# A change to a kernel

A Trainium2 kernel in Tile. Each change is traced through the code before it is run; then its result is given, and at the end why.

## The inputs

From the reference program:

~~~python
D_MODEL = 2048
BATCH = 1
SEQ = 512
DEPTH = 1
N_MIXERS = 4
PLE_DIM = 256
EPS = 1e-6
BLOCK = 128
SWA_HEADS = 32
SWA_KV_HEADS = 4
SWA_HEAD_DIM = 64
SWA_GROUP = SWA_HEADS // SWA_KV_HEADS
SWA_WIDTH = SWA_HEADS * SWA_HEAD_DIM
SWA_KV_WIDTH = SWA_KV_HEADS * SWA_HEAD_DIM
WINDOW = 128
REL_BUCKETS = 32
REL_MAX_DIST = 128
CONV_WIDTH = D_MODEL
CONV_TAPS = 3
SSM_WIDTH = D_MODEL
SSM_GROUP = 16
SSM_STATE = 64
SSM_GROUPS = SSM_WIDTH // SSM_GROUP
DT_MIN = 1e-3
DT_MAX = 1e-1
FOX_HEADS = 32
FOX_HEAD_DIM = 64
FOX_WIDTH = FOX_HEADS * FOX_HEAD_DIM
kernel_name = 'hybrid_swa_conv_s5_fox_trunk'
~~~

The reference program's inputs, by name, type and shape:

~~~text
x: float32 [1, 512, 2048]
p: float32 [1, 1, 512, 256]
norm_g: float32 [1, 2048]
final_g: float32 [2048]
rel_bias: float32 [32, 32]
swa_w_in: float32 [1, 2048, 4608]
swa_w_out: float32 [1, 2048, 2048]
swa_sinks: float32 [1, 32]
conv_w_in: float32 [0, 2048, 8192]
conv_kernel: float32 [0, 3, 2048]
conv_w_out: float32 [0, 2048, 2048]
ssm_w_in: float32 [0, 2048, 4096]
ssm_lam_re: float32 [0, 128, 64]
ssm_lam_im: float32 [0, 128, 64]
ssm_log_dt: float32 [0, 128]
ssm_b_re: float32 [0, 128, 64, 16]
ssm_b_im: float32 [0, 128, 64, 16]
ssm_c_re: float32 [0, 128, 16, 64]
ssm_c_im: float32 [0, 128, 16, 64]
ssm_d: float32 [0, 2048]
ssm_w_glu: float32 [0, 2048, 4096]
ssm_b_glu: float32 [0, 4096]
ssm_w_out: float32 [0, 2048, 2048]
fox_w_in: float32 [0, 2048, 8192]
fox_w_fg: float32 [0, 2048, 32]
fox_b_fg: float32 [0, 32]
fox_w_out: float32 [0, 2048, 2048]
ple_proj: float32 [1, 256, 2048]
ple_norm: float32 [1, 2048]
ple_gate: float32 [1, 2048, 2048]
~~~

## The kernel

This version passes the check below. Parts that the changes do not touch are left out, as marked.

~~~python
from contextlib import ExitStack
from functools import partial as partial_of
import numpy as np
import concourse.bass as bass
import concourse.tile as tile
from concourse import mybir
from concourse.masks import make_identity
from concourse._compat import with_exitstack
F32 = mybir.dt.float32
F32R = mybir.dt.float32r
AF = mybir.ActivationFunctionType
ALU = mybir.AluOpType
AX = mybir.AxisListType
PSUM = bass.MemoryType.PSUM
D = 2048
S = 512
P = 128
KC = D // P
NB = S // P
HEADS = 32
KVH = 4
HD = 64
PAIRS = HEADS // 2
TWOS = PAIRS // 2
HB = P // 2
UNITS = S // HB
QB = P // 4
KEYS = P + QB
BUCKETS = 32
MAX_DIST = 128
WINDOW = 128
PLE = 256
EPS = 1e-6
MASKED = -3.0e38
TOEP = 384
WARM = 24
XW = S + 1 + 768
def bucket_of(dist):
    exact = BUCKETS // 2
    d = np.maximum(dist, 1).astype(np.float32)
    large = exact + (
        np.log(d / exact) / np.log(MAX_DIST / exact) * (BUCKETS - exact)
    ).astype(np.int32)
    large = np.minimum(large, BUCKETS - 1)
    return np.where(dist < exact, dist, large).astype(np.int32)
@with_exitstack
def trunk_kernel(ctx: ExitStack, tc: tile.TileContext, a: dict):
    nc = tc.nc
    def pool(name, bufs=1, **kw):
        return ctx.enter_context(tc.tile_pool(name=name, bufs=bufs, **kw))
# ... lines 51 to 54 left out
    others = {"s": banks_s.enter_context(tc.tile_pool(name="psum_s", bufs=2, space=PSUM))}
    pn = const.tile([P, KC], F32, name="pn")
# ... lines 57 to 60 left out
    more = mid.enter_context(tc.tile_pool(name="more", bufs=KC // 2))
    def quarter(name):
        return whole.tile([P, 4, S], F32, tag="quarter", name=name)
    def bank(name, tag):
        return others.get(tag, psum).tile([P, 512], F32, tag=tag, name=name)
    WE = 1024
    class Weights:
        def __init__(self, ahead):
            self.srcs, self.ahead, self.raw, self.made = [], ahead, [], []
            self.todo, self.asked, self.apart = [], 0, False
        def add(self, src):
            self.srcs.append(src)
        def load(self, upto):
            for i in range(len(self.raw), upto):
                self.raw.append(wpool.tile([P, WE], F32, tag="wraw", name=f"wraw{i}"))
                nc.sync.dma_start(self.raw[i], self.srcs[i])
        def _make(self, i):
            self.load(min(i + 2, len(self.srcs)))
            raw = self.raw[i]
            hi = wpool.tile([P, WE], F32R, tag="whi", name=f"whi{i}")
            lo = wpool.tile([P, WE], F32R, tag="wlo", name=f"wlo{i}")
            nc.scalar.copy(hi, raw)
            nc.vector.tensor_sub(lo, raw, hi.bitcast(F32))
            self.made.append(tuple(t.rearrange("p (k c) -> p k c", k=8) for t in (hi, lo)))
        def get(self, i):
            while self.asked <= min(i + self.ahead, len(self.srcs) - 1):
                self.todo.append(partial_of(self._make, self.asked))
                self.asked += 1
            while self.todo and not (self.apart and i < len(self.made)):
                self.todo.pop(0)()
            return self.made[i]
    W = Weights(ahead=2)
    def mm3(ps, sh, sl, mh, ml, first, last, more=False):
        nc.tensor.matmul(ps, sh, mh, start=first, stop=False, skip_group_check=more)
        nc.tensor.matmul(ps, sh, ml, start=False, stop=False, skip_group_check=more)
        nc.tensor.matmul(ps, sl, mh, start=False, stop=last, skip_group_check=more)
    sinkb = const.tile([P, TWOS], F32, name="sinkb")
    ident = const.tile([P, P], F32, name="ident")
    make_identity(nc, ident)
    warm = const.tile([P, 1], F32, tag="one", name="warm")
    nc.vector.memset(warm, 1.0)
    nc.scalar.activation(warm, warm, AF.Sqrt)
    ones = nc.const_aps.tensor(1.0, [P, P], mybir.dt.bfloat16)
    warm_ps = bank("warm_ps", "o")
    for _ in range(WARM):
        nc.tensor.matmul(warm_ps[:, :P], ones, ones, start=True, stop=True)
    xh, xl = [], []
    q_ps = {t: bank(f"qps{t}", "p") for t in range(2)}
    blank = quarter("blank")[:, 0, : P // 2]
    nc.vector.memset(blank, 0.0)
    zeros = blank.bitcast(mybir.dt.bfloat16)
    row_of_ones = nc.const_aps.tensor(1.0, [P, S], mybir.dt.bfloat16)
    for t in range(2):
        nc.tensor.matmul(q_ps[t], zeros, row_of_ones, start=True, stop=False, skip_group_check=True)
    kt_ps = [bank(f"ktps{t}", "s") for t in range(2)]
    v_ps = [bank(f"vps{t}", "ttoo"[t]) for t in range(NB)]
    rstd1 = const.tile([P, NB], F32, name="rstd1")
    ssq1 = const.tile([P, NB], F32, tag="sums", name="ssq1")
    def run(gen):
        for _ in gen:
            pass
    def rsqrt_mean(out, ssq, n, nm):
        w = out.shape[-1]
        of = nm if w == 1 else "r"
        ms, rt, y, t = (
            const.tile([P, 1 if w == 1 else NB], F32, tag=f"{v}_{of}", name=f"{v}_{nm}")[:, :w]
# ... lines 127 to 129 left out
        nc.scalar.activation(rt, ms, AF.Sqrt)
        yield
        nc.vector.reciprocal(y, rt)
        nc.vector.tensor_mul(t, y, y)
        nc.vector.tensor_mul(t, t, ms)
        nc.vector.tensor_scalar(t, t, -0.5, 1.5, op0=ALU.mult, op1=ALU.add)
        nc.vector.tensor_mul(out, y, t)
    q_at = {int(0.5 + 3.516 * (c // 2)) - 3 + c % 2: c for c in range(2, PAIRS)}
    kinds, g = [], 0
    for m in range(2 * PAIRS - 2):
        if m in q_at:
            kinds.append(("q", q_at[m]))
        else:
            kinds.append(("g", g))
# ... lines 144 to 147 left out
    kvq = mid.enter_context(tc.tile_pool(name="kvq", bufs=1))
    rb = kvq.tile([P, S], F32, name="rb")
    pre = ExitStack()
    start_pool = pre.enter_context(tc.tile_pool(name="start", bufs=3))
    front = ExitStack()
    for k in range(KC):
# ... lines 154 to 159 left out
        both = start_pool.tile([P, 2 * 768], F32R, tag="w0s", name=f"w0s{k}")
        high_at, low_at = {512: 0, 0: 256, 256: 512}, {256: 768, 0: 1024, 512: 1280}
        def part_of(at, c, n=256):
            return both[:, at[c] : at[c] + n]
        def two_of(at):
            return both[:, min(at[0], at[256]) : max(at[0], at[256]) + 256].rearrange("p (n c) -> p n c", n=2)
        half = S // 2
        xw = start_pool.tile([P, XW], F32, tag="xw", name=f"xw{k}")
        parts = {0: (0, 2 * half + 1, XW), 1: (0, 3 * half + 1, XW)}.get(k, (0, XW))
        for c0, c1 in zip(parts, parts[1:]):
            nc.sync.dma_start(xw[:, c0:c1], a["first"][k][:, c0:c1])
        xr = xw[:, : 2 * (2 * half + 1)].rearrange("p (n c) -> p n c", n=2)[:, :, :half]
        g1 = xw[:, half : half + 1]
        w_at = {512: half + 1, 0: 3 * half + 1, 256: 4 * half + 1}
        room = acts if k < KC // 2 else more
        h = room.tile([P, S], F32R, tag="ah", name=f"xh{k}")
        l = room.tile([P, S], F32R, tag="al", name=f"xl{k}")
        h2, l2 = (v.rearrange("p (n c) -> p n c", n=2) for v in (h, l))
        def high(n=slice(0, 2)):
            nc.scalar.mul(h2[:, n], xr[:, n], g1)
        def low(n=slice(0, 2)):
            nc.vector.scalar_tensor_tensor(
                out=l2[:, n], in0=xr[:, n], scalar=g1, in1=h2[:, n].bitcast(F32), op0=ALU.mult, op1=ALU.subtract
            )
        def weights(c, n, cast):
            src = xw[:, w_at[c] : w_at[c] + n]
            to, rest = part_of(high_at, c, n), part_of(low_at, c) if n == 256 else two_of(low_at)[:, ::-1]
            cast(to, src)
            if n > 256:
                src, to = src.rearrange("p (n c) -> p n c", n=2), two_of(high_at)
            nc.vector.tensor_sub(rest, src, to.bitcast(F32))
# ... lines 191 to 238 left out
        if 3 <= k < 3 + NB:
            t = k - 3
            xn = quarter(f"xn{t}").rearrange("p k t -> p (k t)")
            nc.sync.dma_start(xn, a["x"][t * P : (t + 1) * P, :])
            nc.scalar.activation(xn, xn, AF.Square, accum_out=ssq1[:, t : t + 1])
        if k == 9:
            run(rsqrt_mean(rstd1, ssq1, D, "r1"))
            rdram = tc.dram_tile([NB, P], F32, name="rdram")
            nc.gpsimd.dma_start(rdram.rearrange("t p -> p t"), rstd1)
            nc.gpsimd.dma_start(rb, rdram.rearrange("t p -> (t p)").partition_broadcast(P))
        if k == 10:
            for h in range(4):
                nc.sync.dma_start(sinkb[QB * h : QB * h + QB], a["sinks"][h].partition_broadcast(QB))
            nc.sync.dma_start(pn, a["ple_norm"])
    W.load(3)
    W.get(0)
    Q = {}
    def evac_q(c, ps, to=None):
        to = ps if to is None else to
        d, u = divmod(c, 2)
        if u == 0:
            Q[d] = kvq.tile([P, S // QB, 4, QB], F32R, tag="q", name=f"q{d}", bufs=2)
        halves = slice(0, 64), slice(64, 128)
        def scaled():
            nc.vector.scalar_tensor_tensor(out=to, in0=ps, scalar=HD ** -0.5, in1=rb, op0=ALU.mult, op1=ALU.mult)
        def split(low):
            for e in range(2):
                src = to[halves[e]].rearrange("p (s q) -> p s q", q=QB)
                hi, lo = Q[d][halves[e], :, 2 * u + e], Q[d][halves[1 - e], :, 2 * u + e]
                if low:
                    nc.vector.tensor_sub(lo, src, hi.bitcast(F32))
                else:
                    nc.scalar.copy(hi, src)
        return scaled, partial_of(split, False), partial_of(split, True)
    during = ExitStack()
# ... lines 274 to 276 left out
        )
    )
    misc = quarter("misc")
    first_q = [evac_q(c, q_ps[c], misc[:, 3 * c]) for c in range(2)]
    for part in (first_q[0][0], first_q[1][0], *first_q[0][1:], *first_q[1][1:]):
        part()
    kt = [kvq.tile([P, S], F32, name=f"kt{t}") for t in range(2)]
    K = {}
    def make_key(h):
        t, e = divmod(h, 2)
        k = K[h] = kvq.tile([P, S // QB, 2, QB], F32R, tag="k", name=f"k{h}", bufs=2)
        same = slice(64 * e, 64 * e + 64)
        def part(low):
            src = kt[t][same].rearrange("p (j k) -> p j k", k=QB)
            for o in (slice(0, 64), slice(64, 128)):
                if low:
                    nc.vector.tensor_sub(k[o, :, 1], src, k[same, :, 0].bitcast(F32))
                else:
                    nc.scalar.copy(k[o, :, 0], src)
        return partial_of(part, False), partial_of(part, True)
    heads = lambda v: v.rearrange("p (h d) -> p h d", h=KVH)
    V = [kvq.tile([P, KVH, 2, HD], F32R, name=f"V{t}") for t in range(NB)]
    def split(dst, v):
        return (
            lambda: nc.scalar.copy(dst[:, :, 0, :], heads(v)),
            lambda: nc.vector.tensor_sub(dst[:, :, 1, :], heads(v), dst[:, :, 0, :].bitcast(F32)),
        )
    nc.vector.tensor_mul(kt[0], kt_ps[0], rb)
    for part in make_key(0):
        part()
    nc.vector.tensor_mul(kt[1], kt_ps[1], rb)
    full = quarter("values").rearrange("p k (t c) -> p (k t) c", t=2)
    values = [full[:, t] for t in range(NB)]
# ... lines 310 to 331 left out
    spsum = mid.enter_context(tc.tile_pool(name="psum_w", bufs=1, space=PSUM))
    operands = mid.enter_context(tc.tile_pool(name="operands", bufs=1, reuse_waits="tile"))
    apool = mid.enter_context(tc.tile_pool(name="attn", bufs=1, reuse_waits="tile"))
    U, T, PT, O, gates, biases = {}, {}, {}, {}, {}, {}
    DV = operands.tile([P, NB - 1, 2, KVH * 2 * HD], F32R, name="DV")
    twice = operands.tile([P, KVH * 2 * HD], F32R, name="twice")
    def spread_first():
        src = V[0][:HB].rearrange("p h l d -> p (h l d)").bitcast(F32)
        for o in range(2):
            nc.sync.dma_start(twice[HB * o : HB * o + HB].bitcast(F32), src)
    diffs = {}
    def make_diff(n):
        if n == 1:
            diffs["all"] = quarter("diffs").rearrange("p k t -> p (k t)")
        w = KVH * HD
        v = values[0] if n == 3 else diffs["all"][:, 3 * S + (n - 1) * w : 3 * S + n * w]
        lower, upper = slice(0, HB), slice(HB, P)
        nc.gpsimd.tensor_sub(v[lower], values[n][lower], values[n - 1][lower])
        nc.gpsimd.tensor_sub(v[upper], values[n - 1][upper], values[n][upper])
        dst = diffs["all"][:, (n - 1) * S : n * S].bitcast(F32R)
        diffs[n] = split(dst.rearrange("p (h l d) -> p h l d", h=KVH, l=2), v)
    def spread_diff(n):
        src = diffs["all"][:, (n - 1) * S : n * S]
        for b in range(2):
            for o in range(2):
                nc.sync.dma_start(DV[HB * o : HB * o + HB, n - 1, b].bitcast(F32), src[HB * b : HB * b + HB])
    def first_chores(i, step):
        if step == 0 and i < NB - 1:
            make_diff(i + 1)
        if step == 0 and i == 1:
            spread_first()
        if step and 1 <= i < NB:
            diffs[i][step - 1]()
        if step == 2 and 1 <= i - 1 < NB:
            spread_diff(i - 1)
        if step and 1 <= i - 2 < NB:
            split(V[i - 2], values[i - 2])[step - 1]()
    def load_bias(d):
        biases[d] = apool.tile([P, KEYS], F32, tag="bias", name=f"bias{d}", bufs=2)
        for h in range(4):
            src = bass.AP(
                tensor=tdram.tensor, offset=tdram.offset + (4 * d + h) * TOEP + P - QB, ap=[[1, QB], [1, KEYS]]
            )
            nc.sync.dma_start(biases[d][QB * h : QB * h + QB], src)
    def scores(i):
        d, g = divmod(i, UNITS)
        if g == 4 and d + 1 < TWOS:
            load_bias(d + 1)
        of_keys = K[d // 2].rearrange("p j l k -> p (j l k)")
        s_ps = spsum.tile([P, 2, S], F32, tag="w", name=f"s{i}")
        number = [min(2 * g + u + 1, 5) * QB for u in range(2)]
        for u in range(2):
            first, n = max(2 * g + u - 4, 0), number[u]
            st = Q[d][:, 2 * g + u].rearrange("p h q -> p (h q)")
            nc.tensor.matmul(s_ps[:, u, : 2 * n], st, of_keys[:, first * 2 * QB : (first * QB + n) * 2], start=True, stop=True)
        W = KEYS + 2
        t = apool.tile([P, 2, W], F32, tag="t", name=f"t{i}", bufs=3)
        at = t[:, 0, 0:1]
        def two(of, stride, n):
            return bass.AP(tensor=at.tensor, offset=at.offset + of, ap=[at.ap[0], [stride, 2], [1, n]])
        def by_block(out, u, n):
            of = s_ps[:, u, : 2 * n].rearrange("p (j l k) -> p l j k", l=2, k=QB)
            return out.rearrange("p (j k) -> p j k", k=QB), of[:, 0], of[:, 1]
        late = QB if g >= 2 else 0
        seen = [t[:, 0, 0 : P + 1], t[:, 1, 1 + late : P + 2 + late] if late else t[:, 1, 0 : P + 1]]
        near = P if g else HB
        if g == 0:
            seen = [v[:, : near + 1] for v in seen]
        both = two(0, W + 1 + late if late else W, near + 1)
        pr = [t[:, u, 1 + late * u : 1 + late * u + near] for u in range(2)]
        nc.gpsimd.tensor_copy(two(0, W + W - 1 if late else W, 1), sinkb[:, d : d + 1].unsqueeze(1).to_broadcast([P, 2, 1]))
        for u, n in enumerate(number):
            if n < near:
                nc.gpsimd.memset(t[:, u, 1 + n : 1 + near], MASKED)
        yield
        bias = biases[d][:, ::-1]
        if g < 2:
            for u, n in enumerate(number):
                blocks_of, high, low = by_block(t[:, u, 1 : 1 + n], u, n)
                nc.vector.tensor_add(blocks_of, high, bias[:, KEYS - n :].rearrange("p (j k) -> p j k", k=QB))
            for u, n in enumerate(number):
                blocks_of, high, low = by_block(t[:, u, 1 : 1 + n], u, n)
                nc.vector.tensor_add(blocks_of, low, blocks_of)
        else:
            x = t[:, :, 1 : 1 + KEYS].rearrange("p u (j k) -> p u j k", k=QB)
            of = s_ps[:, :, : 2 * KEYS].rearrange("p u (j l k) -> p u l j k", l=2, k=QB)
            spread = bias.rearrange("p (j k) -> p j k", k=QB).unsqueeze(1).to_broadcast([P, 2, KEYS // QB, QB])
            nc.vector.tensor_add(x, of[:, :, 0], spread)
            nc.vector.tensor_add(x, of[:, :, 1], x)
            nc.vector.tensor_max(two(1, W + P, QB), t[:, :, 1 : 1 + QB], t[:, :, 1 + P : 1 + KEYS])
        sm = apool.tile([P, 24], F32, tag="sm", name=f"sm{i}", bufs=4)
        nc.vector.tensor_reduce(sm[:, 0:2], both, axis=AX.X, op=ALU.max, negate=True)
        yield
        for u in range(2):
            su = seen[u]
            nc.scalar.activation(su, su, AF.Exp, bias=sm[:, u : u + 1], accum_out=sm[:, 2 + u : 3 + u])
        yield
        nc.vector.reciprocal(sm[:, 4:6], sm[:, 2:4])
        yield
        T[i] = operands.tile([P, 2, P], F32, tag="pr", name=f"pr{i}", bufs=3)
        for u in range(2):
            out, src = T[i][:, u], pr[u]
            if g == 0:
                out = T[i][:, 0, u * HB : (u + 1) * HB]
            if late and (g + u) % 2:
                out = out.rearrange("p (h k) -> p h k", h=2)[:, ::-1]
                src = src.rearrange("p (h k) -> p h k", h=2)
            nc.scalar.mul(out, src, sm[:, 4 + u : 5 + u])
    def turn(i):
        d, g = divmod(i, UNITS)
        pr = T.pop(i)
        pt = bank(f"pt{i}", "t")[:, :256]
        for u in range(2 if g else 1):
            nc.tensor.transpose(pt[:, u * P : (u + 1) * P], pr[:, u, :], ident)
        r = operands.tile([P, 2, 256], F32R, tag="r", name=f"r{i}", bufs=2)
        rh, rl = (r[:, l].rearrange("p (h u q) -> p u h q", h=4, u=2) for l in range(2))
        src = pt.rearrange("p (u h q) -> p u h q", u=2, h=4)
        if g == 0:
            lower, upper = slice(0, HB), slice(HB, P)
            nc.scalar.copy(rh[lower, 0], src[lower, 0])
            nc.scalar.copy(rl[upper, 1], src[upper, 0])
            nc.vector.tensor_sub(rh[upper, 0], src[lower, 0], rh[lower, 0].bitcast(F32))
            nc.vector.tensor_sub(rh[upper, 1], src[upper, 0], rl[upper, 1].bitcast(F32))
            nc.scalar.copy(rh[lower, 1], rl[upper, 1].bitcast(F32))
        else:
            nc.scalar.copy(rh, src)
            nc.vector.tensor_sub(rl, src, rh.bitcast(F32))
        yield
        own = None
        if g >= 2:
            own = operands.tile([P, 2, 256], F32R, tag="own", name=f"own{i}", bufs=2)
            rows = slice(0, P) if g % 2 else slice(0, HB)
            flat = lambda v: v[rows].rearrange("p l (u q) -> p (l u) q", q=HB)
            sign = -1 if g % 2 else 1
            nc.gpsimd.affine_select(
                out=flat(own), in_=flat(r).bitcast(F32), pattern=[[0, 8], [sign, HB]], compare_op=ALU.is_ge, fill=0.0,
                base=-HB - 1 if g % 2 else 0, channel_multiplier=-sign,
            )
        PT[i] = (r, own)
        yield
        if own is not None:
            here, there = slice(HB, P), slice(0, HB)
            if g % 2 == 0:
                here, there = there, here
            nc.scalar.copy(own[there, 0], own[here, 1].bitcast(F32))
    def weigh(i):
        d, g = divmod(i, UNITS)
        n, b = divmod(g, 2)
        kv = d // 2
        r, own = PT.pop(i)
        if g == 0:
            U[d] = apool.tile([P, 2, S], F32, tag="u", name=f"u{d}", bufs=3)
        if b == 0:
            O[d] = bank(f"o{i}", "o").rearrange("p (b u e q) -> p b u e q", b=2, u=2, e=2)
        ops = O[d]
        out = ops[:, b].rearrange("p u e q -> p (u e q)")
        first = V[0 if n == 0 else n - 1 + b][:, kv]
        if g == 0:
            nc.tensor.matmul(out, twice[:, kv * 2 * HD : (kv + 1) * 2 * HD], r[:, 0], start=True, stop=True)
        for low in range(2 if g else 0):
            nc.tensor.matmul(out, first, r[:, low], start=low == 0, stop=own is None and low == 1)
        if own is not None:
            nc.tensor.matmul(
                out, DV[:, n - 1, b, kv * 2 * HD : (kv + 1) * 2 * HD], own[:, 0], start=False, stop=True
            )
        yield
        if b:
            dst = U[d][:, :, n * P : (n + 1) * P].rearrange("p u (b q) -> p b u q", b=2)
            lower, upper = slice(0, 64), slice(64, 128)
            tmp = [apool.tile([P, 2, 2, HB], F32, tag=f"tmp{e}", name=f"tmp{e}_{i}", bufs=1) for e in range(2)]
            for e, (o, x) in enumerate(((lower, upper), (upper, lower))):
                nc.scalar.copy(tmp[e][o], ops[x, :, :, e, :])
            for e, o in enumerate((lower, upper)):
                nc.vector.tensor_add(dst[o], ops[o, :, :, e, :], tmp[e][o])
        if g == UNITS - 1:
            for c in (2 * d, 2 * d + 1):
                weighed.add(c)
                if c in open_gates:
                    idle.append(partial_of(gate_value, c))
    weighed, open_gates = set(), set()
    chores, idle = [], []
    def gate_value(c):
        src = gates[c // 4][:, c % 4, :]
        nc.vector.scalar_tensor_tensor(
            out=src, in0=src, scalar=0.5, in1=U[c // 2][:, c % 2], op0=ALU.mult, op1=ALU.mult
        )
    def open_gate(c, ps):
        x = gates[c // 4][:, c % 4, :]
        def opened():
            nc.vector.scalar_tensor_tensor(out=x, in0=ps, scalar=1.0, in1=x, op0=ALU.add, op1=ALU.mult)
            open_gates.add(c)
            if c in weighed:
                idle.append(partial_of(gate_value, c))
        return (
            lambda: nc.vector.tensor_mul(x, ps, rb),
            lambda: nc.scalar.activation(ps, x, AF.Tanh, scale=0.5),
            opened,
        )
    def blk(t):
        return slice(t * P, (t + 1) * P)
    rooms = []
    ORDER_OUT = ORDER_PLE = (1, 7, 6, 5, 3, 4)
    SMALL = {
# ... lines 535 to 544 left out
    def block(nm, r, c, jj, m):
        r = r if nm == "w_out" else 3 - r
        return a[nm][2 * (c - 1) + jj, 4 * (r - 1) + m]
    SUMS = [("w_out", 7), ("w_out", 5), ("w_out", 6), ("w_out", 4), ("ple_gate", 7), ("ple_gate", 5)]
    BASE = {7: (1, 2), 5: (1, 1), 6: 7, 4: 6}
    MORE = {7: (2, 2), 5: (1, 2), 6: (1, 1), 4: (2, 1)}
    def small_block(nm, r, c, m):
        return block(nm, 2, 1, c - 1, 2 * (r - 1) + m)
    def sum_small(nm, q):
        for m in range(2):
            t = summed["small", nm, q, m] = tc.dram_tile([P, WE], F32, name=f"small_{nm}_{q}_{m}")
            copies.append((t, small_block(nm, *BASE[q], m) if q in (7, 5) else summed["small", nm, BASE[q], m]))
            adds.append((t, small_block(nm, *MORE[q], m)))
# ... lines 558 to 568 left out
    SUM_STEPS = 2 * len(copies) + 6
    SUMS_EARLY = 16
    def sum_weights(i):
        if i % 2 == 0 and i // 2 < len(copies):
            nc.sync.dma_start(*copies[i // 2])
        elif i % 2 == 1 and 0 <= i // 2 - 3 < len(adds):
            nc.gpsimd.dma_start(*adds[i // 2 - 3], accum_op=ALU.add, max_dma_last_dim=8192)
    class Pieces:
        def __init__(self):
            self.specs, self.base, self.made, self.grown, self.due = [], {}, {}, {}, []
        def add(self, kind, srcs, key=None):
            self.specs.append((kind, srcs, key))
        def _prepare(self, i):
# ... lines 582 to 588 left out
            else:
                if kind == "seed":
                    t = self.grown[key] = rooms[0].tile([P, WE], F32, tag="grown", name=f"grown{i}", bufs=8)
                else:
                    self.raws += 1
                    if far_from <= i < far_to:
                        t = rooms[0].tile([P, WE], F32, tag="grown", name=f"braw{i}", bufs=8)
                    elif rooms and i >= far_to and self.raws % 4 == 0:
                        t = rooms[0].tile([P, WE], F32, tag="fourth", name=f"braw{i}")
                    else:
                        t = wpool.tile([P, WE], F32, tag="wraw", name=f"braw{i}")
                nc.sync.dma_start(t, src)
            self.base[i] = t
        def _split(self, i):
            raw = self.base.pop(i)
            hi = wpool.tile([P, WE], F32R, tag="whi", name=f"bhi{i}")
            lo = wpool.tile([P, WE], F32R, tag="wlo", name=f"blo{i}")
            n = raw.shape[-1]
            nc.scalar.copy(hi[:, :n], raw)
            nc.vector.tensor_sub(lo[:, :n], raw, hi[:, :n].bitcast(F32))
            self.made[i] = tuple([t[:, :512], t[:, 512:]] for t in (hi, lo))
        def split_last(self, k, hi, lo):
            i = len(self.specs) - 8 + k
            raw = self.base.pop(i)
            nc.scalar.copy(hi, raw)
            nc.vector.tensor_sub(lo, raw, hi.bitcast(F32))
            self.made[i] = tuple([t[:, :512], t[:, 512:]] for t in (hi, lo))
        done = raws = 0
        def ahead(self, i):
            last = len(self.specs) - 9
            for n in range(max(i, 0), min(i + 6, last) + 1):
                kind = self.specs[n][0]
                if n not in self.base and n >= self.done and kind not in ("grow", "again", "emb") and (kind == "seed" or n <= i + (5 if far_from <= n < far_to else 4 if i >= far_to else 3)):
                    self._prepare(n)
            first = at_ple[ORDER_PLE[0], 0][0] - 4
            if first <= i < first + 4 and seeds[i - first] not in self.base:
                self._prepare(seeds[i - first])
            while self.done <= min(i + 2, last):
                self._split(self.done)
                self.done += 1
        def get(self, i):
            self.ahead(i)
            key = self.specs[i][2]
            if key is not None:
                n = next((n for n in range(i + 1, len(self.specs)) if self.specs[n][2] == key), None)
                if n is not None:
                    self.due.append((i + (2 if self.specs[i][0] == "seed" else 3), n))
                    self.due.sort()
            while self.due and self.due[0][0] <= i:
                self._prepare(self.due.pop(0)[1])
            return self.made.pop(i)
    B = Pieces()
    def add_stage(nm, order):
        at = {}
# ... lines 643 to 667 left out
    EMBEDS = {
        (6, 1): [(1, 1)], (5, 0): [(5, 0)], (5, 1): [(5, 1)], (3, 0): [(3, 0)], (3, 1): [(3, 1)],
    }
    EMBED_AT = [
# ... lines 672 to 677 left out
    class Forms:
        def __init__(self, quarters, nm):
            self.q, self.nm, self.made = quarters, nm, {}
        def steps(self, p):
            self.made[p] = []
            for h in range(2):
# ... lines 684 to 693 left out
                for n in range(2):
                    v = src[:, 2 * n : 2 * n + 2]
                    fh = acts.tile([P, 2, 256], F32R, tag="ah", name=f"fh{self.nm}{p}_{h}{n}")
                    fl = acts.tile([P, 2, 256], F32R, tag="al", name=f"fl{self.nm}{p}_{h}{n}")
# ... lines 698 to 709 left out
    def projections():
        parts = {}
        for m, (kind, c) in enumerate(kinds):
            while any(v in chores for v in parts.get(m - 2, ())):
                chores.pop(0)()
            ps = bank(f"{kind}ps{c}", "p")
            for k in range(KC):
                if m == len(kinds) - 1 and k % 8 == 0:
                    B.ahead(k // 8 - 2)
                if m == len(kinds) - 1 and 2 <= k:
                    next(first_form, None)
                wh, wl = W.get(2 * m + k // 8)
                mm3(ps, wh[:, k % 8, :], wl[:, k % 8, :], xh[k], xl[k], k == 0, k == KC - 1)
                if k == KC - 1:
                    if kind == "g" and c % 4 == 0:
                        gates[c // 4] = quarter(f"gate{c // 4}")
                    parts[m] = (evac_q if kind == "q" else open_gate)(c, ps)
                    chores.extend(parts[m])
                yield
    proj = projections()
    load_bias(0)
    W.apart = True
    for n in range(KC):
        next(proj)
        if n % 4 == 3 and W.todo:
            W.todo.pop(0)()
    blocks = TWOS * UNITS
    def sums_in(i):
        if i == 0:
            return range(0, SUMS_EARLY, 2)
        if i < 4:
            return range(4 * i + 3, min(4 * i + 7, SUMS_EARLY), 2)
        n, of = SUM_STEPS - SUMS_EARLY, blocks - 4
        return range(SUMS_EARLY + (i - 4) * n // of, SUMS_EARLY + (i - 3) * n // of)
    left = KC * (len(kinds) - 1)
    def some(of, n=1):
        for _ in range(min(n, len(of))):
            of.pop(0)()
    softmax = iter(())
    for i in range(blocks + 3):
        before, softmax = softmax, scores(i) if i < blocks else iter(())
        turned = turn(i - 2) if 2 <= i < blocks + 2 else iter(())
        value = weigh(i - 3) if 3 <= i else iter(())
        next(turned, None)
        next(value, None)
        next(softmax, None)
        next(turned, None)
        next(before, None)
        next(softmax, None)
        first_chores(i, 0)
        if i in (6, 20, 36):
            idle.extend(make_key(1 + i // 16))
        todo = left // (blocks + 2 - i) if i < blocks + 2 else 0
        left -= todo
        for n in range(max(todo, 6)):
            if n < todo:
                next(proj)
            if n == 0:
                first_chores(i, 1)
                some(W.todo)
                some(chores or idle)
            elif n == 2:
                next(turned, None)
                next(value, None)
                if len(chores) > 1:
                    some(chores)
            elif n == 3:
                next(softmax, None)
            elif n == 4:
                first_chores(i, 2)
                some(chores or idle)
            elif n == 5:
                next(softmax, None)
        if i < blocks:
            for n in sums_in(i):
                sum_weights(n)
    for _ in proj:
# ... lines 787 to 794 left out
    x1s = late.tile([P, 4, NB, 512], F32, name="x1s")
    x1 = [x1s[:, j] for j in range(4)]
    ssq2 = const.tile([P, NB, 4], F32, name="ssq2")
    ssq3 = const.tile([P, NB, 5], F32, name="ssq3")
    chain = {}
    def banks(p, jj, nm):
        if p in (6, 5, 3):
            return chain[jj]
        tag = "sp"[jj] if p != 7 else "to"[jj] if nm == "o" else "t"
        ps = [bank(f"{nm}{p}_{jj}_{tb}", tag) for tb in range(2)]
        if p == 1:
            chain[jj] = ps
        return ps
    later = []
    def some_later(parts):
        for _ in range(-(-len(later) // parts)):
            later.pop(0)()
    def unit(p, jj, at, forms, todo, between=lambda m, ps: None):
        ps = banks(p, jj, forms.nm)
        f = forms.made[p]
# ... lines 815 to 826 left out
    def load_x(j, queue):
        queue.dma_start(x1[j], a["x"].rearrange("(t p) d -> p t d", p=P)[:, :, j * 512 : (j + 1) * 512])
    def partial(nm):
        return late.tile([P, 2, 2, 512], F32, tag="partial", name=nm, bufs=3)
# ... lines 831 to 834 left out
    ROOT_AT = (6, 0, 2), (6, 1, 0)
    def squares(t, j):
        nc.scalar.activation(s2[:, 1, t % 2], x1[j][:, t, :], AF.Square, accum_out=ssq2[:, t, j : j + 1])
    hT, swapped = {}, {}
    def turn(kp, th, tag):
        g = kp // 2
        if g not in hT:
            hT[g] = swapped[(g + 2) % 4] = quarter(f"hT{g}")
        tp = bank(f"tp{kp}_{th}", tag)
        for n in range(2):
            k = 2 * kp + n
            for tb in range(2):
                src = x1[k // 4][:, 2 * th + tb, (k % 4) * P : (k % 4 + 1) * P]
                nc.tensor.transpose(tp[:, (2 * n + tb) * P : (2 * n + tb + 1) * P], src, ident)
        for n in range(2):
            k = 2 * kp + n
            nc.scalar.mul(hT[g][:, k % 4, th * 256 : th * 256 + 256], tp[:, n * 256 : n * 256 + 256], pn[:, k : k + 1])
    SQ = P // 4
    apart, gathered = {}, {}
    def turn_blocks(j, th):
# ... lines 855 to 857 left out
        else:
            t = late.tile([P, WE], F32, tag="e", name=f"blocks{j}_{th}", bufs=2)
        to = t.rearrange("p (a k t q) -> p t k a q", a=4, k=4, t=2)
# ... lines 861 to 866 left out
    def gather_blocks(j, th):
        src = apart[j, th].rearrange("(b i) (a x) -> a i b x", b=4, a=4)
        room = s1[:, j % 2] if not th else s7[:, 0 if j == 1 else j % 2] if j != 0 else s2[:, 0]
        to = gathered[j, th] = room.rearrange("p n c -> p (n c)")
        for quad in range(4):
            nc.gpsimd.dma_start(to[SQ * quad : SQ * quad + SQ].rearrange("p (b x) -> p b x", b=4), src[quad])
    def scale_turned(j, th):
        if j not in hT:
            hT[j] = swapped[(j + 2) % 4] = quarter(f"hT{j}")
        src = gathered[j, th].rearrange("p (b k t q) -> p k b t q", b=4, k=4, t=2)
        for n in range(4):
            to = hT[j][:, n, th * 256 : th * 256 + 256].rearrange("p (t b q) -> p b t q", t=2, b=4)
            nc.scalar.mul(to, src[:, n], pn[:, 4 * j + n : 4 * j + n + 1])
# ... lines 880 to 889 left out
    def turns_due(at):
        for part, j, th in turns_at.get(at, ()):
            part(j, th)
# ... lines 893 to 897 left out
    def add_to_x(j, t, sign, ps):
        xt = x1[j][:, t, :]
        if sign > 0:
            nc.vector.tensor_add(xt, ps, xt)
        else:
            nc.vector.tensor_sub(xt, xt, ps)
        missing[j, t] -= 1
        if not missing[j, t]:
            if j >= 2 and t >= 2:
                squares(t, j)
            else:
                squares_due.append(partial_of(squares, t, j))
    class Small:
        def __init__(self, nm, quarters, at, add_up, tags, due):
            self.due = due
            self.nm, self.q, self.at, self.add_up, self.tags = nm, quarters, at, add_up, tags
            self.sums, self.forms, self.made, self.ps, self.done = None, {}, {}, {}, {}
        def form(self, q):
            if self.sums is None:
                at = late.tile([P, WE], F32, tag={"o": "fourth", "g": "spare"}[self.nm], name=f"small_sums_{self.nm}")
# ... lines 918 to 926 left out
            fh, fl = (
                acts.tile([P, 2, 256], F32R, tag=tag, name=f"small_{tag}{self.nm}{q}").rearrange(
# ... lines 929 to 945 left out
        def prepare(self, q):
            next(self.made.setdefault(q, self.form(q)))
# ... lines 948 to 975 left out
    class Embedding:
        def __init__(self, at):
            self.at, self.done = at, 0
            flat = lambda v: v.rearrange("p a b c -> p (a b c)")
            v1, v7 = flat(s1), flat(s7)
            self.b1, self.b4, self.b5 = v7[:, :512], v7[:, 512:WE], v7[:, WE:]
            self.b2, self.b3 = v1[:, :WE], v1[:, WE:]
            self.p = s2[:, 0]
            self.forms, self.X, self.temp = {}, {}, {}
            self.next = 0
        def src(self, r, c, jj):
            return a["ple_proj"][(r - 1) * P : r * P, (2 * (c - 1) + jj) * 512 : (2 * (c - 1) + jj + 1) * 512]
        def left(self):
            self.left_of = late.tile([P, 2, 512], F32, tag="spare", name="left_of")
# ... lines 990 to 1026 left out
        def make_forms(self):
            r = self.p
            high, low = (late.tile([P, WE], F32R, tag="e", name=f"p_{v}", bufs=2) for v in ("high", "low"))
            rest = late.tile([P, D], F32R, tag="fg", name="p_rest")
# ... lines 1031 to 1039 left out
            def split(q, v):
                fh, fl = at[q]
                nc.scalar.copy(fh, v)
                nc.vector.tensor_sub(fl, v, fh.bitcast(F32))
# ... lines 1044 to 1055 left out
        def times(self, q, piece, half, banks, first=False):
            fh, fl = self.forms[q]
            (bh, bl) = (v[half] for v in piece)
            for tb in range(2):
                mm3(banks[tb], fh[:, blk(tb)], fl[:, blk(tb)], bh, bl, first, True, True)
        def bank_pair(self, name, tag):
            return [bank(f"{name}{self.done}_{tb}", tag) for tb in range(2)]
        def room(self, c):
            return late.tile([P, 2, 512], F32, tag="grown", name=f"made{c}_{self.done}", bufs=8)
        def keep(self, c, jj, fill, to=None):
            to = self.room(c) if to is None else to
            for tb in range(2):
                fill(to[:, tb], tb)
            nc.gpsimd.dma_start(embeds[c, jj], to)
# ... lines 1070 to 1113 left out
    def add_y(p, jj, tb, ps):
        c11, c12, c21, c22 = ((2 * v + jj, 2 * u + tb) for u in range(2) for v in range(2))
        whither = {
            1: [(c11, -1)], 7: [(c22, 1), (c21, -1)], 6: [(c21, -1)], 5: [(c22, 1)], 3: [(c12, 1)],
            4: [(c21, 1)],
        }[p]
        for (j, t), sign in whither:
            add_to_x(j, t, sign, ps)
# ... lines 1122 to 1126 left out
    waiting = {(7, 0): (1, 0), (6, 0): (1, 1)}
    held = {}
    fg = None
    last_out = ExitStack()
    for n, p in enumerate(ORDER_OUT):
# ... lines 1132 to 1138 left out
        for jj in range(2):
            later.extend(held.pop(waiting.get((p, jj)), ()))
            calls = iter(range(4))
            def between(m, ps):
                if (p, jj, m) in EMBED_AT:
                    embedding.slot()
                q = small_steps.get((p, jj, m))
                if q is not None:
                    small_out.prepare(q)
                for q in SMALL["w_out"].get((p, jj), {}).get(m, ()):
                    small_out.product(q)
            def todo():
                step = next(calls)
                part = x_at.get((p, jj, step))
# ... lines 1153 to 1187 left out
    power = const.tile([P, NB], F32, name="power")
    nc.gpsimd.memset(power, -0.5)
    def power_of_mean(out, ssq, nm):
        w = out.shape[-1]
        ms = const.tile([P, NB], F32, tag="ms_r", name=f"ms_{nm}")[:, :w]
        nc.vector.tensor_scalar(ms, ssq, 1.0 / D, EPS, op0=ALU.mult, op1=ALU.add)
        yield
        nc.gpsimd.tensor_tensor(out, ms, power[:, :w], op=ALU.pow)
    rstd2 = const.tile([P, NB], F32, name="rstd2")
    ss2 = const.tile([P, NB], F32, tag="sums", name="ss2")
    done = {t: 0 for t in range(NB)}
    embed_of = {}
    def load_embeds(c, jj):
        t = embed_of[c, jj] = late.tile([P, 2, 512], F32, tag="e", name=f"e{c}_{jj}", bufs=2)
        nc.sync.dma_start(t, embeds[c, jj])
    def embeds_for(of, which):
        return {t: embed_of[of, which][:, t % 2] for t in ((2, 3) if of == 5 else (0, 1))}
# ... lines 1205 to 1232 left out
    def gain(j):
        return fg[:, j * 512 : (j + 1) * 512]
    def by_gain(t, j):
        nc.vector.tensor_mul(x1[j][:, t, :], x1[j][:, t, :], gain(j))
    def store(t, j):
        nc.sync.dma_start(a["out"][t * P : (t + 1) * P, j * 512 : (j + 1) * 512], x1[j][:, t, :])
    def row(t, j, yn):
        xt = x1[j][:, t, :]
        nc.vector.scalar_tensor_tensor(out=xt, in0=xt, scalar=yn, in1=gain(j), op0=ALU.mult, op1=ALU.mult)
# ... lines 1242 to 1259 left out
    def gate_later(*v):
        zs = gate(*v)
        steps = [[partial_of(next, z, None) for z in zs] for _ in range(4 if v[0] == "sum" else 3)]
        if v[0] in (5, 3, "sum"):
            moved.append(steps.pop())
        if v[0] == "sum":
            moves.extend(steps.pop())
        if v[:2] == (5, 0):
            steps.insert(0, [lambda: None])
        later[:0] = [step for of in steps for step in of]
# ... lines 1270 to 1272 left out
    lower, upper = slice(0, 288), slice(288, 512)
    opened = {}
    def open_bank(jj, tb, tag, c=slice(0, 512)):
        ps = opened[jj, tb, c.start] = bank(f"open{jj}_{tb}_{c.start}", tag)
        nc.scalar.mul(ps[:, c], s2[:, jj, tb, c], -1.0)
# ... lines 1278 to 1280 left out
    def split_last(k):
        if k % 2 == 0:
            rooms4[k // 2] = quarter(f"last{k}").rearrange("p k t -> p (k t)").bitcast(F32R)
        tag = {"tag": "grown", "bufs": 8} if k else {"tag": "spare"}
        lo = late.tile([P, WE], F32R, name=f"low{k}", **tag)
        B.split_last(k, rooms4[k // 2][:, k % 2 * WE : (k % 2 + 1) * WE], lo)
    def add_small(j, t, sign, ps):
        v = s1[:, j, t]
        (nc.vector.tensor_add if sign > 0 else nc.vector.tensor_sub)(v, *((ps, v) if sign > 0 else (v, ps)))
# ... lines 1290 to 1295 left out
    for n, p in enumerate(ORDER_PLE[:-1]):
# ... lines 1297 to 1304 left out
        for jj in range(2):
            calls = iter(range(4))
            def todo():
# ... lines 1308 to 1321 left out
                if (p, jj, step) == (3, 1, 0):
                    fg = late.tile([P, D], F32, tag="fg", name="fg")
# ... lines 1324 to 1350 left out
            def between(m, ps):
                if (p, m) == (7, 3):
                    gate(p, jj, ps, None)
                q = ple_steps.get((p, jj, m))
                if q is not None:
                    small_ple.prepare(q)
                for q in SMALL["ple_gate"].get((p, jj), {}).get(m, ()):
                    small_ple.product(q)
                if (p, jj, m) == (6, 1, 1):
                    later.append(partial_of(gate_later, "sum", 0, None, embeds_for(1, 0)))
# ... lines 1361 to 1377 left out
    def block(jj, tb, c=slice(0, 512), share=1.0):
        ps = opened[jj, tb, c.start]
        for k in range(8):
            fh, fl = f[k // 2]
            bh, bl = B.made[at_ple[4, jj][k // 2]]
            mm3(
                ps[:, c], fh[:, k % 2, blk(tb)], fl[:, k % 2, blk(tb)], bh[k % 2][:, c], bl[k % 2][:, c],
                False, k == 7, True,
            )
        return gated(2 + tb, jj, ps[:, c], s2[:, jj, tb, c], embed_of[4, jj][:, tb], c, share)
# ... lines 1388 to 1390 left out
    for _ in range(2):
# ... lines 1392 to 1396 left out
    yn2 = const.tile([P, 3], F32, name="yn2")
    ssum = const.tile([P, 3], F32, name="ssum")
    nc.gpsimd.memset(power[:, 3:], 0.5)
    def rows_by_gain(t):
        for j in (2, 3):
            row(t, j, yn2[:, t : t + 1])
            store(t, j)
    def rows_by_root(t, js):
        for j in js:
            nc.scalar.mul(x1[j][:, t, :], x1[j][:, t, :], yn2[:, t : t + 1])
            store(t, j)
# ... lines 1408 to 1447 left out
    base, yn = (const.tile([P, 1], F32, name=f"{v}_3") for v in ("base", "yn"))
# ... lines 1449 to 1464 left out
    def scaled(x):
        nc.vector.tensor_scalar_mul(x, x, yn)
    xs = [x1[j][:, 3, :] for j in range(4)]
    def scaled_by_gain(x, c):
        nc.vector.scalar_tensor_tensor(out=x, in0=x, scalar=yn, in1=gain(1)[:, c], op0=ALU.mult, op1=ALU.mult)
# ... lines 1470 to 1482 left out
    tiles = lambda v: f(v.reshape(KC, P, -1, P).transpose(2, 1, 0, 3).reshape(-1, P, KC * P))
# ... lines 1484 to 1511 left out
def kernel(**inputs):
# ... lines 1513 to 1516 left out
    for name, v in laid_out(inputs).items():
        arrays[f"in_{name}"] = v
        aps[name] = nc.dram_tensor(f"in_{name}", v.shape, mybir.dt.from_np(v.dtype), kind="ExternalInput").ap()
    aps["out"] = nc.dram_tensor("out_0", (S, D), F32, kind="ExternalOutput").ap()
# ... lines 1521 to 1525 left out
~~~

## The check

Each version is built for the chip and then run in the instruction-level simulator with its race detector on. The run must end, and the outputs must be finite and agree with the reference within bounds. A version can fail by a data race, a semaphore race, a deadlock, NaN or inf, wrong values, a read of memory that it has not written, or a refusal by the build. The simulator fills memory that was never written with NaN and refuses most reads of bytes that still belong to an earlier tile. Tile gives a tile its slot at its first write; tiles of one tag take their slots in the order in which the code first writes them, while other ready work may be reordered; a deadlock over slots is found when the kernel is built.

## Change 1, to the kernel above

~~~diff
--- before.py
+++ after.py
@@ -134,7 +134,7 @@
         nc.vector.tensor_mul(t, t, ms)
         nc.vector.tensor_scalar(t, t, -0.5, 1.5, op0=ALU.mult, op1=ALU.add)
         nc.vector.tensor_mul(out, y, t)
-    q_at = {int(0.5 + 3.516 * (c // 2)) - 3 + c % 2: c for c in range(2, PAIRS)}
+    q_at = {int(0.5 + 3.333 * (c // 2)) - 3 + c % 2: c for c in range(2, PAIRS)}
     kinds, g = [], 0
     for m in range(2 * PAIRS - 2):
         if m in q_at:
@@ -385,7 +385,7 @@
             st = Q[d][:, 2 * g + u].rearrange("p h q -> p (h q)")
             nc.tensor.matmul(s_ps[:, u, : 2 * n], st, of_keys[:, first * 2 * QB : (first * QB + n) * 2], start=True, stop=True)
         W = KEYS + 2
-        t = apool.tile([P, 2, W], F32, tag="t", name=f"t{i}", bufs=3)
+        t = apool.tile([P, 2, W], F32, tag="t", name=f"t{i}", bufs=2)
         at = t[:, 0, 0:1]
         def two(of, stride, n):
             return bass.AP(tensor=at.tensor, offset=at.offset + of, ap=[at.ap[0], [stride, 2], [1, n]])
@@ -428,32 +428,49 @@
         yield
         nc.vector.reciprocal(sm[:, 4:6], sm[:, 2:4])
         yield
-        T[i] = operands.tile([P, 2, P], F32, tag="pr", name=f"pr{i}", bufs=3)
         for u in range(2):
-            out, src = T[i][:, u], pr[u]
+            nc.scalar.mul(pr[u], pr[u], sm[:, 4 + u : 5 + u])
+        yield
+        a, v = divmod(i, 2)
+        if not v:
+            T[a] = operands.tile([P, 512], F32, tag="turned", name=f"turned{a}", bufs=2)
+        to = T[a].rearrange("p (j v u q) -> p v u j q", j=4, v=2, u=2)[:, v]
+        for u in range(2):
+            out, src = to[:, u], pr[u].rearrange("p (j q) -> p j q", q=QB)
             if g == 0:
-                out = T[i][:, 0, u * HB : (u + 1) * HB]
+                out = to[:, 1, 2 * u : 2 * u + 2]
             if late and (g + u) % 2:
-                out = out.rearrange("p (h k) -> p h k", h=2)[:, ::-1]
-                src = src.rearrange("p (h k) -> p h k", h=2)
-            nc.scalar.mul(out, src, sm[:, 4 + u : 5 + u])
+                out, src = (w.rearrange("p (x y) q -> p x y q", x=2) for w in (out, src))
+                out = out[:, ::-1]
+            nc.vector.transpose(out, src)
+    apart_of, back = {}, {}
+    def within(v, a):
+        return v[:, :, QB if a % (UNITS // 2) == 0 else 0 :]
+    def send(a):
+        apart_of[a] = tc.dram_tile([P, 512], F32, name=f"turned_of{a}")
+        nc.sync.dma_start(*(within(v.rearrange("p (j x) -> p j x", j=4), a) for v in (apart_of[a], T.pop(a))))
+    def fetch(a):
+        back[a] = operands.tile([P, 512], F32, tag="back", name=f"back{a}", bufs=2)
+        src = apart_of.pop(a).rearrange("(h k) (j x) -> j k h x", h=4, j=4)
+        for j in range(4):
+            to = back[a][QB * j : QB * j + QB].rearrange("p (h x) -> p h x", h=4)
+            nc.sync.dma_start(within(to, a), within(src[j], a))
     def turn(i):
-        d, g = divmod(i, UNITS)
-        pr = T.pop(i)
-        pt = bank(f"pt{i}", "t")[:, :256]
-        for u in range(2 if g else 1):
-            nc.tensor.transpose(pt[:, u * P : (u + 1) * P], pr[:, u, :], ident)
+        g = i % UNITS
+        a, v = divmod(i, 2)
+        src = back[a].rearrange("p (h v x) -> p v h x", h=4, v=2)[:, v]
         r = operands.tile([P, 2, 256], F32R, tag="r", name=f"r{i}", bufs=2)
-        rh, rl = (r[:, l].rearrange("p (h u q) -> p u h q", h=4, u=2) for l in range(2))
-        src = pt.rearrange("p (u h q) -> p u h q", u=2, h=4)
         if g == 0:
+            rh, rl = (r[:, l].rearrange("p (h u q) -> p u h q", h=4, u=2) for l in range(2))
+            src = src[:, :, QB:]
             lower, upper = slice(0, HB), slice(HB, P)
-            nc.scalar.copy(rh[lower, 0], src[lower, 0])
-            nc.scalar.copy(rl[upper, 1], src[upper, 0])
-            nc.vector.tensor_sub(rh[upper, 0], src[lower, 0], rh[lower, 0].bitcast(F32))
-            nc.vector.tensor_sub(rh[upper, 1], src[upper, 0], rl[upper, 1].bitcast(F32))
+            nc.scalar.copy(rh[lower, 0], src[lower])
+            nc.scalar.copy(rl[upper, 1], src[upper])
+            nc.vector.tensor_sub(rh[upper, 0], src[lower], rh[lower, 0].bitcast(F32))
+            nc.vector.tensor_sub(rh[upper, 1], src[upper], rl[upper, 1].bitcast(F32))
             nc.scalar.copy(rh[lower, 1], rl[upper, 1].bitcast(F32))
         else:
+            rh, rl = (r[:, l].rearrange("p (h x) -> p h x", h=4) for l in range(2))
             nc.scalar.copy(rh, src)
             nc.vector.tensor_sub(rl, src, rh.bitcast(F32))
         yield
@@ -480,7 +497,7 @@
         kv = d // 2
         r, own = PT.pop(i)
         if g == 0:
-            U[d] = apool.tile([P, 2, S], F32, tag="u", name=f"u{d}", bufs=3)
+            U[d] = apool.tile([P, 2, S], F32, tag="u", name=f"u{d}", bufs=2)
         if b == 0:
             O[d] = bank(f"o{i}", "o").rearrange("p (b u e q) -> p b u e q", b=2, u=2, e=2)
         ops = O[d]
@@ -498,11 +515,11 @@
         if b:
             dst = U[d][:, :, n * P : (n + 1) * P].rearrange("p u (b q) -> p b u q", b=2)
             lower, upper = slice(0, 64), slice(64, 128)
-            tmp = [apool.tile([P, 2, 2, HB], F32, tag=f"tmp{e}", name=f"tmp{e}_{i}", bufs=1) for e in range(2)]
+            tmp = apool.tile([P, 2, 2, HB], F32, tag="tmp", name=f"tmp_{i}", bufs=1)
             for e, (o, x) in enumerate(((lower, upper), (upper, lower))):
-                nc.scalar.copy(tmp[e][o], ops[x, :, :, e, :])
+                nc.scalar.copy(tmp[o], ops[x, :, :, e, :])
             for e, o in enumerate((lower, upper)):
-                nc.vector.tensor_add(dst[o], ops[o, :, :, e, :], tmp[e][o])
+                nc.vector.tensor_add(dst[o], ops[o, :, :, e, :], tmp[o])
         if g == UNITS - 1:
             for c in (2 * d, 2 * d + 1):
                 weighed.add(c)
@@ -746,10 +763,10 @@
         for _ in range(min(n, len(of))):
             of.pop(0)()
     softmax = iter(())
-    for i in range(blocks + 3):
+    for i in range(blocks + 7):
         before, softmax = softmax, scores(i) if i < blocks else iter(())
-        turned = turn(i - 2) if 2 <= i < blocks + 2 else iter(())
-        value = weigh(i - 3) if 3 <= i else iter(())
+        turned = turn(i - 6) if 6 <= i < blocks + 6 else iter(())
+        value = weigh(i - 7) if 7 <= i else iter(())
         next(turned, None)
         next(value, None)
         next(softmax, None)
@@ -759,15 +776,21 @@
         first_chores(i, 0)
         if i in (6, 20, 36):
             idle.extend(make_key(1 + i // 16))
-        todo = left // (blocks + 2 - i) if i < blocks + 2 else 0
+        todo = left // (blocks + 6 - i) if i < blocks + 6 else 0
         left -= todo
         for n in range(max(todo, 6)):
             if n < todo:
                 next(proj)
+            if n == 4 and i % 2 == 0 and 2 <= i <= blocks:
+                send(i // 2 - 1)
+            if n == 2 and i % 2 == 0 and 4 <= i <= blocks + 2:
+                fetch(i // 2 - 2)
             if n == 0:
                 first_chores(i, 1)
                 some(W.todo)
                 some(chores or idle)
+            elif n == 1:
+                next(before, None)
             elif n == 2:
                 next(turned, None)
                 next(value, None)
~~~

### Trace

1. The hunks, in order.
- `q_at`: factor 3.516 becomes 3.333, which reorders query and gate projections in `kinds`.
- `t`: tag "t" goes from 3 to 2 slots, shape unchanged.
- Tail of `scores`: `pr[u]` is scaled in place, then `nc.vector.transpose` writes `T[a]`, [P, 512], tag "turned", 2 slots, shared by two units.
- `send`, `fetch`: a DRAM tile per pair, then `back`, [P, 512], 2 slots.
- `turn`: reads `back` instead of PSUM bank "t".
- `u`: 3 to 2 slots. `tmp0`, `tmp1` become one `tmp`.
- Main loop: 71 trips; `turn(i - 6)`, `weigh(i - 7)`, pace over `blocks + 6`, new `next(before)` at n == 1.

2. Generator pacing. `scores(i)` has six sections. Trip i runs four: two before the n loop, then n == 3 (exp) and n == 5 (reciprocal). Trip i+1 runs the in-place mul at `next(before, None)` and the transposes at n == 1. `max(todo, 6)` guarantees that n reaches 5. Units 0 and 1 transpose in trips 1 and 2; `send(0)` is trip 2, n == 4; `fetch(0)` is trip 4, n == 2; `turn(0)` is trip 6. Middle: unit 33 transposes in trip 34, `send(16)` is trip 34 n == 4, `fetch(16)` trip 36, `turn(32)` trip 38. Last: unit 63 transposes in trip 64, `send(31)` trip 64, `fetch(31)` trip 66, `turn(63)` trip 69, `weigh(63)` trip 70, the last of `range(71)`. Every producer precedes its consumer.

3. Do the transposes give the same matrix as the old full one? The Trainium skill (VectorE) says the engine transposes 32×32 blocks independently, SBUF to SBUF. Block (head h, key block j) keeps its place, so row h*32+k of column block j holds key 32j+k across queries. `fetch` reads `"(h k) (j x) -> j k h x"` into partitions 32j..32j+31, giving [key, h, (v u q)]. `turn` picks v and gets [P, 4, 64] with x = (u q), which matches the old r layout `(h u q)`. The odd-parity swap of 64-key halves is now `(x y)` reversed over x: the same permutation.

4. Is anything unwritten read? With g == 0, `pr[u]` has 64 columns, j has 2 entries, and `out = to[:, 1, 2 * u : 2 * u + 2]` fills the u=1 place for all four j. The u=0 place, x 0..31 with v=0, stays unwritten. Units with g == 0 are 8d, so a = 4d, and `within` drops x < QB exactly when `a % 4 == 0`, in both send and fetch. `turn` reads `src[:, :, QB:]` there: [P, 4, 32], keys of u=0 in the lower 64 partitions, as before. With g == 1, number is 96 and 128; the `memset` to MASKED covers the shortfall and exp makes it zero. Nothing unwritten is touched.

5. Names and legality. `a, v` become locals of `scores` and `turn`; neither prints a use of the outer dict `a`. Transposes, copies and DMAs have F32 on both sides except the F32R copies in `turn`, as before. The operands of the transposes, of the DMAs and in `turn` are in SBUF or DRAM, starting at partitions 0, 32, 64 or 96. The widest transpose AP is [P, 2, 2, 32] with one negative step. The Trainium skill does not say whether a transpose refuses that; no printed line settles it, so a small refusal risk remains.

6. Ordering through DRAM. The skill's DMA page says two DMAs through one queue are not ordered, so `fetch` after `send` on sync needs a semaphore. `apart_of[a]` is a `tc.dram_tile`, tracked by Tile, so the read waits for the write. `rdram` is another store-then-load through such a tile.

7. Slots of the short-lived tags. `t{i}` is last read in trip i+1, n == 1; `t{i+2}` is first written in trip i+2. `turned{a}` lives trips 2a+1..2a+2, its successor starts at 2a+5. `back{a}` lives 2a+4..2a+7 (read only in the first section of `turn`), successor at 2a+8. `r` still spans one trip to the next. The merged `tmp` has each half written and read in the same halves as the separate pair.

8. Space per partition: removed 3072 (pr) + 1312 (t, padded to 32) + 4096 (u) + 1024 (tmp) = 9504 bytes; added 4096 + 4096 = 8192. It shrinks by 1312.

9. Projection order. `q_at` now puts queries at m = 0,1,4,5,7,8,10,11,14,15,17,18,20,21; gates 0..15 are at 2,3,6,9,12,13,16,19,22..29 (the counter's increment is in left-out lines). Pace: 464 steps, 6 per trip through i = 25, then 7; m ends at step 16m. Q[2]: m=4 ends in trip 10, after Q[0]'s last read in trip 7; m=5 in trip 13, before trip 16. Q[4]: trips 26 and 28, needed at 32. Q[7]: trips 49 and 51, Q[5] last read in 47, needed at 56. All in time.

10. Does `u` with 2 slots hold? U[d+2] is first written in trip 8d+24, n == 2, and needs `gate_value(2d+1)` on U[d] finished. d=3: gate 7 (m=19, step 304) ends in trip 47, n == 0; opened at n == 4; its value is popped in trip 48, n == 0, just before U[5]. d=5: gate 11 ends in trip 60, value in trip 62, before 64. d=4: gate 9 (m=23, step 368) ends in trip 56, n == 1, since 366 steps are done after trip 55; U[6] is written in trip 56, n == 2, and `gate_value(9)` comes in trip 57. So in code order U[6] is written before U[4]'s last read.

11. Is that a cycle? The blocked add holds `tmp`, an "o" bank and later weighs. `gate_value(9)` needs the mul on `ps` and `rb`, the tanh and the opened step. Gate 9's matmuls are already issued, its `gates[2]` quarter was written by gate 8, and no step allocates a new tile or reads U[6]. It is ready work that may be moved ahead of the waiting add, so the slot frees. This is the thinnest place.

12. End of the loop. `weigh` and the end of the last projection m=29 (trips 67 to 69) keep their old distance, both shifted by four trips, so `first_form` meets the same finished units. The drain afterwards is left out.

13. Forecast: layout, coverage, space and ordering close. The riskiest new access is U[6]'s first write before `gate_value(9)`; it closes because `open_gate` and `gate_value` use only already placed tiles. Remaining risk is a slot deadlock there, then a refusal of the transpose pattern. A pass is expected.

Verdict before the run: it passes the check (chance of passing: 73 in 100).

### Result

The version deadlocked.

~~~text
DeadlockException: Deadlock detected!
Tile u6_4306 (needed by I-4399, InstTensorTensor from kernel.py::522) is waiting for a slot of tag 'u' of pool 'attn' (bufs=2); all of that tag's slots are held by u4_3277, u5_3789.
Tile back27_4520 (needed by I-4521, InstDMACopy from kernel.py::457) is waiting for a slot of tag 'back' of pool 'operands' (bufs=2); all of that tag's slots are held by back25_4272, back26_4390.
If the tiles on a line above must be live at the same time, raise bufs= for their tag or give some of them another tag.
  line 1544, in kernel: with tile.TileContext(nc) as tc, tc.manual_schedule(engines={mybir.EngineType.PE}):
~~~

## Trying a fix

Step 10 names it: `u6` waits in trip 56 while `u4` still awaits `gate_value(9)`. Step 11 let that gate work overtake the waiting vector add; it does not, and `back27` stalls too. The repair must place `gate_value(9)` before `n == 2` of trip 56, by a faster pace.

~~~diff
--- before.py
+++ after.py
@@ -777,5 +777,5 @@
         if i in (6, 20, 36):
             idle.extend(make_key(1 + i // 16))
-        todo = left // (blocks + 6 - i) if i < blocks + 6 else 0
+        todo = left // (blocks + 4 - i) if i < blocks + 4 else 0
         left -= todo
         for n in range(max(todo, 6)):
~~~

Seven steps per trip now start at trip 12, so gate 9 ends in trip 54 and its value comes in trip 55. Gate 11's comes in trip 60, before 64. The tightest new place is `Q[7]`, first written in trip 47 at `n == 4`, after `scores(47)` has read `Q[5]`. Space is unchanged. The last projection ends in trip 67, ahead of `weigh(63)`; left-out code there, or a value fault hidden so far, is the risk. Chance of passing: 70 in 100.

The patched version passed the check.

The build now completes and the check passes, which bears out the order of code; the patched version was not run on a chip. The patch cures the fault with `bufs=2` kept. It gives up projection work in trips 68 and 69, so trips 68 to 70 have none beside them. "The repair must place `gate_value(9)`" earlier is too strong: a place for `U[6]` other than `U[4]`'s would also remove the wait.

## Why change 1 failed

Tile gives a tile its slot at its first write, so with `bufs=2` the last read of `U[d]` has to be reachable before `U[d+2]` is first written. Here it stood behind that write, on the same engine. Before the change `bufs=3` let `U[6]` follow `U[3]`, whose gate 7 had long been finished.

On a chip. The build stops while the instructions are being ordered, so no program exists and nothing reaches a chip.

The trace in hindsight. Step 10 found the exact place: "in code order U[6] is written before U[4]'s last read". Step 11 then closed it with "It is ready work that may be moved ahead of the waiting add, so the slot frees". That assumed a freedom to reorder, but `during` is a `manual_schedule` region that orders DVE too. Showing that gate 9's chain allocates nothing does not show that it is issued while the add waits.

The printed order was enough to doubt it: `next(value, None)` at n == 2 stands before `some(chores)`, so the multiply, `opened` and `gate_value(9)` all stand behind a vector add waiting for a slot.

Step 7's count for `back` is right in code order, but it assumed that `turn(51)` proceeds. Step 13's statement that ordering closes falls with step 11. The counts in steps 9 and 10 hold. The refusal suspected in step 5 did not occur: the patched version keeps that transpose and builds.

To carry over. When a change cuts a tag's slots, check for each tile whether the last read of the tile it replaces stands before its first write in code order. If that read stands later, it can free the slot only if neither it nor anything it waits for is held behind the blocked write. Where one of them is later work on the engine of that write, and `manual_schedule` orders that engine, the scheduler does not move it ahead.
